# A change to a kernel

A Trainium2 kernel in raw Bass. Each change is traced through the code before it is run; then its result is given, and at the end why.

## The inputs

From the reference program:

~~~python
D_MODEL = 1024
BATCH = 1
SEQ = 2048
DEPTH = 1
D_MIX = D_MODEL
POOL_WINDOWS = (2, 4, 8, 16)
N_POOL_GROUPS = len(POOL_WINDOWS)
POOL_WIDTH = D_MIX // 4
POOL_GROUP = POOL_WIDTH // N_POOL_GROUPS
DIFF_WIDTH = D_MIX // 2
DIFF_HEAD_DIM = 64
DIFF_HEADS = DIFF_WIDTH // (2 * DIFF_HEAD_DIM)
SB_WIDTH = D_MIX - POOL_WIDTH - DIFF_WIDTH
SB_HEAD_DIM = 64
SB_HEADS = SB_WIDTH // SB_HEAD_DIM
D_IN = POOL_WIDTH + 3 * DIFF_WIDTH + 3 * SB_WIDTH
D_FF = -(-(8 * D_MODEL) // (3 * 256)) * 256
Q_BLOCK = 128
EPS = 1e-6
_first_inputs = first_inputs
_narrow_inputs = first_inputs
CHUNK = 128
MIX_WIDTH = D_MODEL
GMLP_WIDTH = MIX_WIDTH // 2
GMLP_GROUP_DIM = 128
N_GMLP_GROUPS = GMLP_WIDTH // GMLP_GROUP_DIM
RET_WIDTH = MIX_WIDTH - GMLP_WIDTH
RET_HEAD_DIM = 128
N_RET_HEADS = RET_WIDTH // RET_HEAD_DIM
ROPE_THETA = 10000.0
PROJ_SIZES = [GMLP_WIDTH, GMLP_WIDTH, GMLP_WIDTH, RET_WIDTH, RET_WIDTH, RET_WIDTH, RET_WIDTH]
PROJ_WIDTH = sum(PROJ_SIZES)
def setup_inputs(seed=0):
    out = dict(first_inputs(seed))
    for name, value in second_inputs(seed + 1).items():
        if name != "x":
            out[name + "_2"] = value
    return out
def setup_inputs(seed=0):
    import zlib
    import numpy as np
    out = dict(_drawn_inputs(seed))
    spreads = {}
    factors = {'lam_q1': 8.0, 'g_pre_2': 2.8, 'ret_gn_g_2': 2.67}
    for name, (base, spread) in spreads.items():
        noise = np.random.default_rng([zlib.crc32(name.encode()), seed]).standard_normal(out[name].shape)
        drawn = base * np.exp(spread * noise) if base else spread * noise
        out[name] = __import__('jax').numpy.asarray(drawn.astype(out[name].dtype))
    for name, factor in factors.items():
        out[name] = (out[name] * factor).astype(out[name].dtype)
    return out
~~~

## The kernel

This version passes the check below. Parts that the changes do not touch are left out, as marked.

~~~python
import itertools
import math
from collections import deque
from contextlib import ExitStack
import numpy as np
import concourse.bass as bass
from concourse import mybir
F32 = mybir.dt.float32
FR = mybir.dt.float32r
I32 = mybir.dt.int32
BF = mybir.dt.bfloat16
ACT = mybir.ActivationFunctionType
ALU = mybir.AluOpType
AX = mybir.AxisListType.X
S = 2048
D = 1024
CT = 512
NC = S // CT
# ... lines 19 to 88 left out
class Ring:
    def __init__(self, n, held=()):
        self.held = [()] * n
        self.n = 0
        for i, h in enumerate(held):
            self.held[i] = tuple(h)
    def take(self, *freed):
        i = self.n % len(self.held)
        self.n += 1
        before, self.held[i] = self.held[i], freed
        return i, before
    def skip(self, n):
        self.n += n
    def all_held(self):
        return tuple(e for h in self.held for e in h)
def blocks_in():
    return [("u", 0, 0)] + [("q", 256 + 256 * i, i) for i in range(2)] + [("k", 768 + 256 * i, i) for i in range(2)] \
        + [("v", 1280 + 256 * i, i) for i in range(2)] + [("q", 1792, 2), ("k", 2048, 2), ("v", 2304, 2)]
def ffn_order():
    order = [("g", 0), ("u", 0)]
    for g in range(1, NG):
        order += [("g", g), ("d", g - 1), ("u", g)]
    return order + [("d", NG - 1)]
def mix_units():
    units = []
    for p in range(2):
        a, c = 2 * p, 2 * p + 1
        units.append(("g", p, [[(128 * a, 128), (512 + 128 * a, 128)], [(128 * c, 128), (512 + 128 * c, 128)], [(1024 + 256 * p, 256)]]))
    for h in range(4):
        o = 1536 + 128 * h
        units.append(("r", h, [[(o, 128), (o + 512, 128)], [(o + 1024, 128), (o + 1536, 128)]]))
    return [units[0], units[2], units[1], units[3], units[4], units[5]]
def blocks_chunk():
    r = [("w_out", "cols", [(256 * i, 256)]) for i in range(4)]
    for kind, g in ffn_order():
        r.append(("w_down", "rows", 256 * g) if kind == "d" else ("w_gate" if kind == "g" else "w_up", "cols", [(256 * g, 256)]))
    r += [("w_in_2", "cols", q) for unit in mix_units() for q in unit[2]]
    return r + [("w_out_2", "cols", [(256 * i, 256)]) for i in range(4)]
def softmax_cost(c, w):
    return (5.0 if c == 0 else 3.5) + 3.5 * w / 512
def sticks_cost(c, w):
    return (3.0 if c == 0 else 2.5) + 2.1 * w / 512
def attention_cost(c):
    widths = [CT if kb < c else 128 * qt + 128 for qt in range(4) for kb in range(c + 1)]
    return sum(4 * softmax_cost(c, w) + 4 * sticks_cost(c, w) for w in widths) + 20
def order_of_work():
    steps = []
    do = steps.append
    blocks = [("w_in", "cols", [(c0, 256)]) for _ in range(NC) for _, c0, _ in blocks_in()] + NC * blocks_chunk()
    wt = {"split": 0, "loaded": 0, "used": 0}
    wslot = [(), ()]
    proj_done, att_done = set(), set()
    pool_stored, att_stored = {}, {c: [] for c in range(NC)}
    kv_first = {}
    def rstd(stream, key, n, c0, width, after, src="ss"):
        do(("rstd", key, n, c0, width, tuple(after), src, tuple(used_rstd[stream])))
        del used_rstd[stream][:]
    used_rstd = {"proj": [], "att": []}
    def projections():
        bank = Ring(4)
        staged = Ring(4)
        mm = {"n": 0}
        late = []
        puts = []
        def put_later(step):
            if puts:
                do(puts.pop(0))
            if step:
                puts.append(step)
        def unit():
            mm["n"] += 1
            return mm["n"] - 1
        def flush(held=0):
            while late:
                late.pop(0)(held)
        def load_half():
            n = wt["loaded"]
            if n < 2 * len(blocks):
                do(("load_w", n, blocks[n // 2]))
                wt["loaded"] += 1
        def split_half():
            n = wt["split"]
            if n < 2 * len(blocks) and n // 2 <= wt["used"]:
                do(("split_w", n, wslot[(n // 2) % 2]))
                wt["split"] += 1
                load_half()
        def next_weights(ahead=True):
            w = wt["used"]
            while wt["split"] < 2 * w + 2:
                split_half()
            wt["used"] += 1
# ... lines 180 to 187 stand in the diff
                evs = None
                if evr:
                    evs = [evr.take(("xh", rd, g, k), ("xl", rd, g, k)) for k in (2 * kp, 2 * kp + 1)]
                do(("turn_x", rd, g, (2 * kp, 2 * kp + 1), b, before, made, kind, free, evs))
        def norm_scale(nm, c, g, engines, after=()):
            rstd("proj", (nm, c, g), 2, 2 * g, 1024, [("sq", nm, c, t) for t in (2 * g, 2 * g + 1)])
            for t in (2 * g, 2 * g + 1):
                do(("scale", nm, c, t, engines[t], (("rstd", nm, c, g),) + tuple(after)))
                used_rstd["proj"].append(("xs", nm, c, t))
        def scaled(nm, c, g):
            return tuple(("xs", nm, c, t) for t in (2 * g, 2 * g + 1))
        def f_block(w, rd, first, done):
            banks = []
            for f in range(2):
                u = unit()
                b, before = bank.take(done("frees", f, u, None))
                banks.append((u, b))
                if first:
                    do(("gemm_f", u, w, f, 0, range(8), b, before, rd))
                    yield 2.9
                else:
                    do(("gemm_f", u, w, f, None, range(4), b, before, rd))
                    yield 2.8
                    do(("gemm_f", u, w, f, None, range(4, 8), b, (), rd))
                    done("do", f, u, b)
                    if f == 0:
                        split_half()
                    yield 2.8
            if first:
                flush(2)
                split_half()
                for f, (u, b) in enumerate(banks):
                    do(("gemm_f", u, w, f, 1, range(8), b, (), rd))
# ... lines 221 to 227 stand in the diff
                for w, done in zip(ws, dones):
                    u = unit()
# ... lines 230 to 239 stand in the diff
        def gw_steps():
            for g in range(4):
                do(("load_gw", g, (("zero", 1),) if g == 0 else (("gws", g - 1), ("gwm", g - 1))))
                for _ in range(4):
                    yield
                b, before = bank.take(("gwm", g))
                do(("make_gw", g, b, before))
                yield
        def ada_steps():
            for na in range(26):
                if na < 24:
                    do(("load_ada", na // 3, na % 3, na))
                if na >= 2:
                    do(("ada", (na - 2) // 3, (na - 2) % 3, na - 2))
                yield
                yield
            b, before = bank.take(("modc",))
            do(("ada_cols", b, before))
            bb = [bank.take(("gpa", n)) for n in range(2)]
            do(("ada_rows", bb))
            kv_first[1] = (("gp", 1), ("gpm", 1))
            kv_first[2] = kv_first[3] = (("gp", 1), ("gpm", 1), ("modc",))
            yield
        do(("start",))
        for t in range(4):
            do(("load_x", "n1", 0, t, ()))
            if t < 2:
                do(("constants_first", t))
        for _ in range(3):
            load_half()
        do(("load_constants",))
        big_free = {0: (), 1: ()}
        ada = itertools.chain(ada_steps(), gw_steps())
        us_all = (("zero", 1),)
        for g in range(2):
            for t in (2 * g, 2 * g + 1):
                do(("square", "n1", 0, t, "xh", "xs", t, (("x", "n1", 0, t),)))
            norm_scale("n1", 0, g, MIXED)
        for c in range(NC):
            rd = ("n1", c)
            turn_round(rd, 0, scaled("n1", c, 0), "n1", big_free[0])
            late.append(lambda held, c=c, rd=rd, free=big_free[1]: turn_round(rd, 1, scaled("n1", c, 1), "n1", free, None, held))
            for nblk, (kind, c0, idx) in enumerate(blocks_in()):
                w = next_weights()
                if kind == "v":
                    def done(what, g, u, b):
                        if what == "frees":
                            return ("ql", u)
                        s, before = staged.take(("qst", u))
                        do(("store_v", c, u, b, s, before, 2 * idx, g))
                        put_later(("put_v", c, u, s, 2 * idx, g))
                    for cost in t_block([w], rd, [done]):
                        if nblk >= 1 and (c, nblk) >= (0, 4):
                            next(ada, None)
                        yield cost
                    us = mm["n"] - 2, mm["n"] - 1
                else:
                    def done(what, f, u, b):
                        nonlocal us_all
                        if what == "frees":
                            return ("uc", u) if kind == "u" else ("ql", u)
                        s, before = staged.take(("ust" if kind == "u" else "qst", u))
                        if kind == "u":
                            do(("store_u", c, u, b, s, before, f))
                            put_later(("put_u", c, u, s, f))
                            us_all = us_all + (("ust", u),)
                        else:
                            do(("store_qk", c, u, kind, b, s, before, 2 * idx + f))
                            put_later(("put_qk", c, u, kind, s, 2 * idx + f))
                    for cost in f_block(w, rd, nblk == 0, done):
                        if nblk >= 1 and (c, nblk) >= (0, 4):
                            next(ada, None)
                        yield cost
                if nblk == 0 and c == 0:
                    do(("constants",))
                if nblk == 1:
                    do(("pool_load", c, us_all, scaled("n1", c, 0) + scaled("n1", c, 1)))
                elif nblk in (2, 3):
                    do(("pool_sums", c, nblk - 2))
                elif nblk == 4:
                    for f in range(2):
                        b, before = bank.take(("po", c, f))
                        do(("pool_mix", c, f, b, before))
                elif nblk == 5:
                    do(("pool_store", c))
                    pool_stored[c] = (("pst", c),)
                    for t in range(4):
                        do(("load_x", "n1" if c < 3 else "y", (c + 1) % NC, t, (("pst", c), ("pm", c, 1))))
                elif nblk in (7, 8) and c < 3:
                    g = nblk - 7
                    for t in (2 * g, 2 * g + 1):
                        do(("square", "n1", c + 1, t, "xh", "xs", t, (("x", "n1", c + 1, t), ("xp", rd, 1, 7))))
                    norm_scale("n1", c + 1, g, MIXED)
            put_later(None)
            big_free = {0: (("mm", us[0]),), 1: (("mm", us[1]),)}
            proj_done.add(c)
            yield 0
        qk_staged = staged.all_held()
        y_free = {0: (("xp", ("n1", 3), 1, 7),), 1: (("xp", ("n1", 3), 1, 7),)}
        def load_y(c, g):
            do(("load_y", c, g, pool_stored[c] + tuple(att_stored[c]) + y_free[g]))
        gb_free = qk_staged
        rows_free = (("gps",),)
        yield "att", 0
        for g in range(2):
# ... lines 345 to 351 stand in the diff
                def done(what, g, u, b):
                    if what == "frees":
                        return ("res", u)
                    do(("add_out", c, u, b, g, 256 * i))
                    if i == 3:
                        for t in (2 * g, 2 * g + 1):
                            do(("square", "n2", c, t, "xh", "xs", t, (("res", u), ("xp", rd, g, 7))))
                        norm_scale("n2", c, g, MIXED)
# ... lines 360 to 368 stand in the diff
            gates = {s: (("xp", rd2, 1, 7),) for s in range(4)}
            made = {}
            for kind, g in ffn_order():
                w = next_weights()
                if kind == "g":
                    held = []
                    def done(what, f, u, b):
                        if what == "frees":
                            return ("sg", u)
                        held.append((u, b))
                        if f:
                            s = 2 * (g % 2)
                            do(("gate", c, held, s, gates[s] + gates[s + 1]))
                    yield from f_block(w, rd2, g == 0, done)
                elif kind == "u":
                    made[g] = ()
                    def done(what, f, u, b):
                        if what == "frees":
                            return ("up", u)
                        s = 2 * (g % 2) + f
                        do(("up", c, u, b, s, f, held[f][0], at_free))
                        gates[s] = (("ah", u), ("al", u))
                        made[g] += (("ah", u), ("al", u))
                    yield from f_block(w, rd2, False, done)
                    if g == NG - 1:
                        big_free = {0: (("mm", mm["n"] - 1),), 1: (("mm", mm["n"] - 1),)}
                else:
                    if g == NG - 2:
                        do(("load_row", "final_norm_g", c, rows_free))
                    ev_free = gb_free
                    for t in range(4):
                        for n in range(2):
                            u = unit()
                            b, before = bank.take(("res", u))
                            do(("gemm_d", u, w, t, n, b, before, made[g]))
                            do(("add_out", c, u, b, t, 512 * n, 512))
                            yield 1.4
                        if t == 1:
                            split_half()
                        if g == NG - 1:
                            free = tuple(e for h in gates.values() for e in h)
                            do(("weigh_row", c, t, (("res", u),) + free))
                            do(("square", "fin", c, t, "xh", "junk", t, (("res", u),) + junk_last))
                            do(("square", "pre", c, t, "xs", "junk", 4 + t, (("yw", c, t), ("sq", "fin", c, t))))
                            junk_last = (("sq", "pre", c, t),)
                            if t % 2:
                                gg = t // 2
                                do(("rstd_pair", c, gg, tuple(used_rstd["proj"])))
                                used_rstd["proj"] = []
                                for s in (t - 1, t):
                                    do(("scale", "pre", c, s, MIXED[s], (("rstd", "pre", c, gg),)))
                                    used_rstd["proj"].append(("xs", "pre", c, s))
                    at_free = (("mm", u),)
                    wslot[w % 2] = (("mm", u),)
            at_last = at_free
            evr = Ring(8, [ev_free] * 8)
            rd = ("pre", c)
            turn_round(rd, 0, scaled("pre", c, 0), "pre", big_free[0], evr)
            late.append(lambda held, rd=rd, free=big_free[1], evr=evr: turn_round(rd, 1, scaled("pre", c, 1), "pre", free, evr, held))
            for t in range(4):
                do(("final_norm", c, t))
                used_rstd["proj"].append(("fn", c, t))
            rows_free = (("fn", c, 3),)
            do(("load_tables", c, at_last + gb_free + junk_last))
            pb_held = [(("xp", rd, 0, 7),)] * 2 + [(("xp", rd, 1, 7),)] * 2
            pbn = 0
            small = Ring(12)
            all4 = bank
            bank = Ring(2, all4.held[0:2])
            turns, keys = Ring(1, all4.held[2:3]), Ring(1, all4.held[3:4])
            small_first = None
            yb_after = None
            ystores = []
            grow = Ring(2)
            pending = deque()
            tmp_after = ()
            def run():
                pending.popleft()()
            def take_small(*freed):
                i, before = small.take(*freed)
# ... lines 449 to 520 left out
            for kind, idx, req in mix_units():
                bufs, last = [], []
# ... lines 523 to 525 left out
                def taken(i):
# ... lines 527 to 529 left out
                    buf_after = pb_held[buf]
                    pb_held[buf] = None
                    bufs.append(buf)
                    last.append(None)
                    def done(what, g, u, b):
                        if what == "frees":
                            return ("pc", u)
                        do(("take_p", u, b, buf, g, buf_after))
                        last[i] = u
                    return done
                groups = [[0, 1]] + [[i] for i in range(2, len(req))] if not nun else [[i] for i in range(len(req))]
                for blk in groups:
                    ws, dones = [], []
                    for i in blk:
                        ws.append(next_weights(len(blk) == 1))
                        dones.append(taken(i))
                        pbn += 1
                    for cost in t_block(ws, rd, dones):
                        if small_first is None and count >= 4:
                            small_first = yb_after = evr.all_held() + gb_free
                        count += 1
                        want = nsteps * count // total
                        while nsteps - len(pending) < want:
                            run()
                        if not nun and count == 4:
                            do(("angles", c, at_last))
                        if not nun and count == 8:
                            do(("rotary_tables", c))
                            tmp_after = (("cs", c),)
                        yield cost
                while pending:
                    run()
                toks = [(("pc", u),) for u in last]
                pending.extend(gmlp_steps(idx, bufs, toks) if kind == "g" else ret_steps(idx, bufs, toks))
                nun += 1
            big_free = {0: (("mm", mm["n"] - 2),), 1: (("mm", mm["n"] - 1),)}
            rd = ("y2", c)
            yfr = tuple(pb_held[2]) + tuple(pb_held[3])
            do(("load_y2", c, 0, tuple(ystores) + yfr))
            def turn_y2(i, kp):
                b, before = bank.take(("xh", rd, i, 2 * kp + 1), ("xl", rd, i, 2 * kp), ("xl", rd, i, 2 * kp + 1))
                do(("turn_x", rd, i, (2 * kp, 2 * kp + 1), b, before, (("y2", c, i),), "y2", big_free[i], None))
            while pending:
                run()
                yield 0.6
                if len(pending) in (5, 4, 3):
                    turn_y2(0, 5 - len(pending))
                if len(pending) == 2:
                    b, before = bank.take(("xh", rd, 0, 6), ("xl", rd, 0, 6))
                    do(("turn_x", rd, 0, (6,), b, before, (("y2", c, 0),), "y2", big_free[0], None))
                    do(("load_y2", c, 1, (("xp", rd, 0, 6),)))
            for kp in range(3):
                turn_y2(1, kp)
            b, before = bank.take(("xh", rd, 1, 6), ("xl", rd, 1, 6))
            do(("turn_x", rd, 1, (6,), b, before, (("y2", c, 1),), "y2", big_free[1], None))
            for i in range(2):
                b, before = bank.take(("xh", rd, i, 7), ("xl", rd, i, 7))
                do(("turn_x", rd, i, (7,), b, before, (("ry", c, 3),), "y2b", big_free[i], None))
            y_free = {0: (("ry", c, 3),), 1: (("xp", rd, 1, 6),)}
            if c < NC - 1:
                yield "att", c + 1
                for g in range(2):
                    load_y(c + 1, g)
            do(("load_row", "gp", c, rows_free))
            bank = Ring(4, bank.held + turns.held + keys.held)
            o_free = small.all_held() + (("xp", rd, 1, 7), ("ry", c, 3)) + tuple(ystores)
            def out_taken(i):
                def done(what, g, u, b):
                    if what == "frees":
                        return ("oc", u)
                    do(("take_o", c, u, b, g, 256 * i, o_free))
                    if i == 3:
                        for t in (2 * g, 2 * g + 1):
                            do(("square", "out", c, t, "o", "junk", t, (("oc", u),)))
                        rstd("proj", ("out", c, g), 2, 2 * g, 1024, [("sq", "out", c, s) for s in (2 * g, 2 * g + 1)])
                        for s in (2 * g, 2 * g + 1):
                            do(("finish", c, s, g))
                            used_rstd["proj"].append(("fy", c, s))
                            if c < NC - 1:
                                do(("load_x", "y", c + 1, s, (("fz", c, s),)))
# ... lines 610 to 617 stand in the diff
        sring, tring, oring = Ring(2), Ring(1), Ring(1)
        pch = Ring(10)
        pt = Ring(2)
        ob_after = [(), ()]
        heads = [(c, j) for c in range(NC) for j in range(6)]
        tiles = [(c, j, qt) for c, j in heads for qt in range(4)]
        blocks_kv = [(c, j, kb) for c, j in heads for kb in (range(c + 1) if j < 4 else range(c, -1, -1))]
        loaded = {"k": 0, "v": 0, "q": 0}
        released = {"k": [], "v": [], "q": []}
        kslot, vslot, qslot = {}, {}, {}
        order = {"k": (kslot, blocks_kv, 4), "v": (vslot, blocks_kv, 4), "q": (qslot, tiles, 3)}
        xid = 0
        def load_ahead():
            more = True
            while more:
                more = False
                for what in "kqv":
                    slots, uses, n = order[what]
                    i = loaded[what]
                    if i >= len(uses) or uses[i][0] not in proj_done:
                        continue
                    if i >= n:
                        if i - n >= len(released[what]):
                            continue
                        after = (released[what][i - n],)
                    else:
                        after = kv_first[i] if what != "q" and i else ()
                    slots[uses[i]] = i % n
                    do(("load_" + what,) + uses[i] + (i % n, after))
                    loaded[what] += 1
                    more = True
        def finish_head(c, j):
            n = 4 if j < 4 else 8
            do(("head_square", c, j, ("o2", c, j, 3), tuple(used_rstd["att"])))
            ob_after[j % 2] = (("yst", c, j),)
            att_stored[c].append(("yst", c, j))
            def scale():
                do(("head_scale", c, j))
                used_rstd["att"].append(("fm", c, j))
            in_halves(1, lambda: rstd("att", ("hd", c, j), n, 8, 512 // n, [("hq", c, j)]))
            in_halves(2, scale)
        soon = deque()
        def in_halves(n, fn, first=False):
            while len(soon) < n:
                soon.append([])
            soon[n - 1].insert(0 if first else len(soon[n - 1]), fn)
        def half(cost):
            yield cost
            for fn in (soon.popleft() if soon else ()):
                fn()
        def step(kind, *a):
            return lambda: do((kind,) + a)
        def scores(c, x, r):
            b, before = sring.take(("ex", x["x"], r) if x["j"] < 4 else ("sz", x["x"], r))
            do(("scores", c, x["x"], r, x["j"], x["qt"], x["kb"], x["w"], kslot[c, x["j"], x["kb"]],
                qslot[c, x["j"], x["qt"]], b, before))
            if r:
                if x["qt"] == 3:
                    released["k"].append(("sc", x["x"], r))
                if x["last"]:
                    released["q"].append(("sc", x["x"], r))
                load_ahead()
            return b
        def weigh(c, x, r, en):
            o_before = ()
            if x["first"] and r == 0:
                _, o_before = oring.take(("o2", c, x["j"], x["qt"]))
            do(("pv", c, x["x"], r, x["j"], x["qt"], x["kb"], x["w"], x["s"], vslot[c, x["j"], x["kb"]], en, x["first"],
                x["last"], o_before))
            if r == 128 // en - 1:
                if x["qt"] == 3:
                    released["v"].append(("pv", x["x"], r))
                    load_ahead()
                if x["last"]:
                    (take_out(c, x, r, en) if c == 0 else in_halves(1, lambda: take_out(c, x, r, en), True))
        def take_out(c, x, r, en):
            do(("take_out", c, x["x"], r, x["j"], x["qt"], en, ob_after[x["j"] % 2]))
            if x["qt"] == 3:
                in_halves(1, lambda: finish_head(c, x["j"]))
        def turn(x, r, src, made):
            b, bbefore = tring.take(("tl", x["x"], r))
            x["s"], sbefore = pt.take(("pv", x["x"], r))
            do(("turn_p", x["x"], r, x["w"], src, made, bbefore))
            do(("split_p", x["x"], r, x["w"], x["s"], sbefore))
        yield "proj", 0
        load_ahead()
        yield 8.0
        m_after = {m: () for m in range(4)}
        for c in range(NC):
            yield "proj", c
# ... lines 708 to 711 left out
            def soft_exp(x, r):
# ... lines 713 to 716 left out
                if r and x["last"]:
                    do(("soft_factors", c, x["g"], m, nc, x["x"]))
                    in_halves(1, step("soft_finish", c, x["g"], m, nc))
            def combine(x):
                do(("combine", x["x"], c, x["g"], x["g"] % 4, x["kb"], x["w"], x["p"]))
                if x["last"]:
                    m_after[x["g"] % 4] = (("cmb", x["x"]),)
            for j in range(4):
                for qt in range(4):
                    for kb in range(nc):
                        x = dict(j=j, qt=qt, g=4 * j + qt, kb=kb, w=CT if kb < c else 128 * qt + 128, first=kb == 0,
                                 last=kb == c, x=xid, p=[], b=[])
                        xid += 1
                        m = x["g"] % 4
                        for r in range(2):
                            x["b"].append(scores(c, x, r))
                            do(("soft_max", x["x"], r, m, x["kb"], x["w"], x["b"][r], x["last"], m_after[m]))
# ... lines 734 to 739 left out
                            yield from half(softmax_cost(c, x["w"]) / 2)
            while any(soon):
                yield from half(0.8)
            aslot, cslot = Ring(7, pch.held[:7]), Ring(3, pch.held[7:])
# ... lines 744 to 751 left out
            for j in (4, 5):
                for qt in range(4):
                    for kb in range(nc)[::-1]:
                        for r in range(2):
                            x = dict(j=j, qt=qt, kb=kb, w=CT if kb < c else 128 * qt + 128, first=kb == c, last=kb == 0, x=xid, r=r)
# ... lines 757 to 763 left out
                            for _ in range(2):
                                yield from half(sticks_cost(c, x["w"]) / 2)
                        xid += 1
            while any(soon):
                yield from half(0.8)
            pch = Ring(10, aslot.held + cslot.held)
# ... lines 770 to 773 left out
    rate = sum(attention_cost(c) for c in range(NC)) / (3 * 112 + 3 * 625 - 95)
# ... lines 775 to 801 left out
def build(nc, I, const, out, scr):
    with ExitStack() as ctx:
# ... lines 804 to 922 left out
        def scale_col(kind, k):
            if kind == "y":
                return PSC[:, k:k + 1] if k < 2 else DGC if k < 6 else SGC
            return {"n1": G1C, "n2": G2C}[kind][:, k:k + 1]
# ... lines 927 to 929 left out
        def tensor_program(pe):
            on = Waits(pe, sig)
            def product(o, Ah, Al, Bh, Bl, first, last):
                pe.matmul(o, Ah, Bh, start=first, stop=False)
                pe.matmul(o, Ah, Bl, start=False, stop=False)
                return pe.matmul(o, Al, Bh, start=False, stop=last)
# ... lines 936 to 962 left out
            def gemm_d(u, w, t, n, b, before, made):
                for e in before + made:
# ... lines 965 to 971 left out
            def turn_x(rd, g, ks, b, before, made, kind, free, evs):
                for e in before + made:
# ... lines 974 to 1004 left out
            def turn_p(x, r, w, p, made, bbefore):
                on.wait_ge(*made)
# ... lines 1007 to 1012 left out
            def pv(c, x, r, j, qt, kb, w, s, vs, en, first, last, o_before):
# ... lines 1014 to 1022 left out
                for i in range(w // 128):
                    pe.matmul(o, hi[:, 128 * i:128 * i + 128], vv[:, i, :, e0:e0 + en], start=first and i == 0 and r == 0,
                              stop=False, skip_group_check=True)
                    m = pe.matmul(o[:, 0:en], lo[:, 128 * i:128 * i + 128], vv[:, i, 0, e0:e0 + en], start=False,
                                  stop=last and i == w // 128 - 1, skip_group_check=True)
# ... lines 1028 to 1065 left out
            def ret_scores(c, h, i, bufs, sm, s, b, before, made):
                for e in before + made:
# ... lines 1068 to 1094 left out
        def scalar_program(act):
# ... lines 1096 to 1141 left out
            def turn_x(rd, g, ks, b, before, made, kind, free, evs):
                for e in free:
# ... lines 1144 to 1225 left out
            def head_square(c, j, made, used):
                n = 4 if j < 4 else 8
                en = 512 // n
                on.wait_ge(*made)
# ... lines 1230 to 1238 left out
            def gate(c, held, s, before):
                for f, (u, b) in enumerate(held):
# ... lines 1241 to 1266 left out
            def gmlp_norm(c, g, gi, B, G, row, made):
                if gi:
                    return
                for e in made:
# ... lines 1271 to 1300 left out
        def vector_program(dve):
# ... lines 1302 to 1366 left out
            def turn_x(rd, g, ks, b, before, made, kind, free, evs):
# ... lines 1368 to 1403 left out
            def pool_load(c, u_stored, free):
                for e in free:
# ... lines 1406 to 1440 left out
            def soft_max(x, r, m, kb, w, b, last, m_after):
                on.wait_ge("sc", x, r)
                nm, _, _ = norm_cols(m, 4 * r + kb, 1)
                if last:
# ... lines 1445 to 1571 left out
            def angles(c, free):
                on.wait_ge("r2l", c)
                for e in free:
# ... lines 1575 to 1595 left out
            def stats4(tag, c, g, cols, made):
                for e in made:
# ... lines 1598 to 1603 left out
            def gmlp_stats(c, g, B, made):
                stats4("gmlp", c, g, lambda i: pbv(B)[:, i, 128:256], made)
            def ret_stats(c, h, bufs):
                stats4("ret", c, h, lambda i: pbv(bufs[0])[:, i, 0:128], (("rc", c, h, 3),))
            def gmlp_norm(c, g, gi, B, G, row, made):
# ... lines 1609 to 1646 left out
            def ret_scores(c, h, i, bufs, sm, s, b, before, made):
# ... lines 1648 to 1690 left out
        def gpsimd_program(pool):
# ... lines 1692 to 1696 left out
            def turn_x(rd, g, ks, b, before, made, kind, free, evs):
# ... lines 1698 to 1738 left out
        def sync_program(sp):
# ... lines 1740 to 1785 left out
            def pool_load(c, u_stored, free):
# ... lines 1787 to 1791 left out
                for e in u_stored + free:
# ... lines 1793 to 1865 left out
            def store_yu(c, made, c0):
                on.wait_ge(*made)
# ... lines 1868 to 1910 left out
def kernel(**inputs):
    import concourse.bacc as bacc
    from concourse.bass_utils import run_bass_kernel_spmd
# ... lines 1914 to 1923 left out
    for name, shape in (("QS", [6, 16, 64, 2, 2, 128]), ("KS", [6, NC, 128, 2, CT]), ("VS", [6, NC, 128, 4, 2, 128]),
# ... lines 1925 to 1929 left out
~~~

## The check

Each version is built for the chip and then run in the instruction-level simulator with its race detector on. The run must end, and the outputs must be finite and agree with the reference within bounds. A version can fail by a data race, a semaphore race, a deadlock, NaN or inf, wrong values, a read of memory that it has not written, or a refusal by the build. The simulator fills memory that was never written with NaN and refuses most reads of bytes that still belong to an earlier tile.

## Change 1, to the kernel above

~~~diff
--- before.py
+++ after.py
@@ -180,8 +180,8 @@
             if ahead:
                 split_half()
             return w
-        def turn_round(rd, g, made, kind, free, evr=None, held=0):
-            for kp in range(4):
+        def turn_round(rd, g, made, kind, free, evr=None, held=0, kps=range(4)):
+            for kp in kps:
                 if kp == 2:
                     bank.skip(held)
                 b, before = bank.take(("xh", rd, g, 2 * kp + 1), ("xl", rd, g, 2 * kp), ("xl", rd, g, 2 * kp + 1))
@@ -221,7 +221,7 @@
                     done("do", f, u, b)
                     yield 2.9
             wslot[w % 2] = (("mm", banks[1][0]),)
-        def t_block(ws, rd, dones):
+        def t_block(ws, rd, dones, ahead=None):
             for g in range(2):
                 if g:
                     flush()
@@ -230,10 +230,15 @@
                     b, before = bank.take(done("frees", g, u, None))
                     for v in range(2):
                         do(("gemm_t", u, w, g, v, b, before if v == 0 else (), rd))
+                        last = ahead and g and w == ws[-1]
+                        if last and not v:
+                            ahead(range(3))
                         if v:
                             if g:
                                 wslot[w % 2] = (("mm", u),)
                             done("do", g, u, b)
+                            if last:
+                                ahead((3,))
                             if g or len(ws) == 1:
                                 split_half()
                         yield 2.9
@@ -345,7 +350,8 @@
             load_y(0, g)
         for c in range(NC):
             rd = ("y", c)
-            turn_round(rd, 0, (("y", c, 0),), "y", big_free[0])
+            if c == 0:
+                turn_round(rd, 0, (("y", c, 0),), "y", big_free[0])
             late.append(lambda held, rd=rd, free=big_free[1]: turn_round(rd, 1, (("y", c, 1),), "y", free, None, held))
             rd2 = ("n2", c)
             def added(i):
@@ -360,9 +366,8 @@
                         big_free[g] = (("mm", u),)
                 return done
             yield from t_block([next_weights(False), next_weights(False)], rd, [added(0), added(1)])
-            for i in (2, 3):
-                yield from t_block([next_weights()], rd, [added(i)])
-            turn_round(rd2, 0, scaled("n2", c, 0), "n2", big_free[0])
+            yield from t_block([next_weights(False), next_weights(False)], rd, [added(2), added(3)],
+                               lambda kps: turn_round(rd2, 0, scaled("n2", c, 0), "n2", big_free[0], kps=kps))
             late.append(lambda held, free=big_free[1]: turn_round(rd2, 1, scaled("n2", c, 1), "n2", free, None, held))
             junk_last = gb_free
             at_free = gb_free
@@ -610,8 +615,8 @@
                         big_free[g] = (("mm", u),)
                 return done
             yield from t_block([next_weights(False), next_weights(False)], rd, [out_taken(0), out_taken(1)])
-            for i in (2, 3):
-                yield from t_block([next_weights()], rd, [out_taken(i)])
+            ahead = (lambda kps: turn_round(("y", c + 1), 0, (("y", c + 1, 0),), "y", big_free[0], kps=kps)) if c < NC - 1 else None
+            yield from t_block([next_weights(False), next_weights(False)], rd, [out_taken(2), out_taken(3)], ahead)
             rows_free = (("fy", c, 3),)
             gb_free = tuple(("out", c, t) for t in range(4)) + (("sq", "out", c, 3),)
     def attention():
~~~

### Trace

1. The hunks, in order.
   - `turn_round` gains `kps=range(4)`. It touches the four-bank PSUM ring and the turn steps of one half `g`.
   - `t_block` gains `ahead`. At `g == 1` on the last weight it calls `ahead(range(3))` after the `v == 0` gemm and `ahead((3,))` after `done`.
   - The turn of `("y", c)` half 0 at the top of the chunk loop stays only for `c == 0`.
   - Output blocks 2 and 3 of the first gemm become one two-weight block, and the turn of `("n2", c)` half 0 moves inside it.
   - The second output gemm gets the same pairing, with the turn of `("y", c + 1)` half 0 moved inside when `c < NC - 1`.

2. Does splitting `kps` lose or repeat a pair? `range(3)` gives kp 0, 1, 2 and `(3,)` gives kp 3, so k = 0..7 are each turned once. The `kp == 2` branch runs `bank.skip(held)` with held = 0, which moves nothing. The late call for half 1 still uses the default `range(4)` with held 2 from `flush(2)`. The callers in the mix units leave `ahead=None`, so `last` is None and neither call runs.

3. Which banks are taken? Name the units of the new block u0 (g0, i2), u1 (g0, i3), u2 (g1, i2), u3 (g1, i3). In the second gemm, `Ring(4, ...)` starts at 0. The first block takes slots 0..3 and the second takes u0..u3 on 0..3.
   - After u3's `v == 0` gemm, kp 0, 1, 2 take slots 0, 1, 2. Their `before` tokens are `("oc", u0)`, `("oc", u1)`, `("oc", u2)`.
   - u3's `v == 1` gemm then writes slot 3, which no turn has.
   - `done("do")` emits `take_o` for u3, and kp 3 takes slot 3 behind `("oc", u3)`.
   
   In the first gemm the starting slot may differ, but four consecutive takes still cover four distinct slots. The tokens there are `("res", u)`, and the argument is the same.

4. Could a turn hit a bank that another engine is reading? The Trainium skill's PSUM page says that a TensorE write beside a ScalarE or VectorE access in one bank and quadrant is a collision. Each turn takes the previous holder's free token, and `turn_x` on PE runs `for e in before + made`, whose header shows it iterating over both. The open bank of u3 lies apart from kp 0..2. A `first_mm` clear covers only its own bank, so the transposes between v = 0 and v = 1 leave u3's written-bits alone.

5. Who still reads half 0 of the turned operand when its replacement is written? The readers are the g = 0 gemms, the last being u1. `big_free[g] = (("mm", u),)` sits in `done`, under `if i == 3:`. At g = 0, i = 3 it gives `big_free[0] = (("mm", u1),)`. The lambda reads `big_free[0]` when called, after u1's `done`, so it sees this value and not one from the previous operand. u0 and the gemms of i = 0, 1 precede u1 on PE, and the TensorE page states that matmuls complete in program order. The g = 1 gemms u2 and u3 belong to half 1. The evacuating engines show `for e in free:` in ScalarE's `turn_x`; the bodies on the others are left out. The overwrite is ordered by the mm token of the true last reader.

6. Is the source of the early n2 turn complete? `made` is `scaled("n2", c, 0)`, which is `("xs", "n2", c, 0)` and `("xs", "n2", c, 1)`. Those steps are emitted by `norm_scale` inside `done` at g = 0, i = 3, before unit u2 begins. By then the half-0 columns 0, 256, 512 and 768 have all had their `add_out` emitted: i = 0, 1 in the first block, u0 and u1 in the second. The square waits `("res", u)` of u1 alone; that this covers u0's columns rests on `add_out` running on one ordered engine, and its body is left out. The i = 0 and i = 1 adds already alternate adjacent unit numbers, so adjacency is not new. Half 1's squares and scales write tiles t = 2 and 3, while the early turn reads tiles 0 and 1.

7. Is the y source of the next chunk ready? `load_y(c + 1, g)` is emitted for both halves before `load_row` and the output blocks, and the turn waits `("y", c + 1, 0)`. That load was already free to land before the output gemm, so its tile could not lawfully share bytes with `o` or the squares' `junk`; reading it earlier adds no writer. For c = 0..2 the early call supplies the turn, for c = 3 `ahead` is None, and c = 0's turn comes from the kept `if`. Thus y chunks 0, 1, 2, 3 are each turned once. The half-1 late entry is appended at the next chunk's start, with `big_free[1]` equal to u3's mm token. It is flushed at g = 1 of the first block, before half 1 is consumed.

8. Do two `next_weights(False)` calls overwrite a weight slot in use? Let the four weights be W..W+3, W even.
   - In the first block at g = 1, W finishes: `wslot[0]` becomes its mm token and one half of W+2 is split into slot 0.
   - After W+1, `wslot[1]` is set and the other half of W+2 is split into slot 0.
   - The next calls find W+2 split, then split both halves of W+3 behind `wslot[1]`, the mm token of W+1. The test `n // 2 <= wt["used"]` holds with used = W+3.
   - In the second block at g = 1, W+2's mm token goes into `wslot[0]` before half of W+4 is split, and the other half follows W+3.
   
   With W odd the slots swap. Each split emits one `load_half`, so the staging lead stays at three halves. `load_w`'s own waits are left out, but its sequence by n is unchanged.

9. Can the new order deadlock? The early turn on PE waits frees of u0..u2, the scales or the y load, all emitted earlier. Its evacuations wait transposes emitted in the same step. u3's `done` comes after and waits u3's `v == 1` gemm, which is emitted before it. kp 3 waits u3's free, emitted just before. None of these moved steps waits on a token produced later in emission order. For example, had kp 3 been in the first call it would have waited on `("res", u3)` from a later step; the split in two avoids that.

10. Does the interleaving of the attention stream shift? A pair of one-weight blocks yields 2 × 2 × 2 = 8 times 2.9; the two-weight block also yields 8 times 2.9. The `yield "att"` markers are unmoved. Placement of steps between yields moves, but cross-stream tokens keep their order. No tile or tensor is added, so space does not grow.

11. The riskiest new access is the evacuation of the early turn into half 0 while the output gemm still runs on half 1. The call-time `big_free[0]`, holding u1's mm token, closes it; the bank reuse closes through the 3 + 1 split. The remaining doubt is in omitted bodies, such as wait elision or the engine of `add_out` and `take_o`. The forecast is a pass.

Verdict before the run: it passes the check (chance of passing: 86 in 100).

### Result

The version passed the check.

## Why change 1 passed

A near version deadlocked:

~~~text
DeadlockException: Deadlock detected!
simulate(): machine quiescent with 38 timeline(s) still parked — deadlock:
  core 0 I-28843: parked on SemWait { wait: SyncWait { sync_type: semaphore, id: 100, ant_name: Some("x_turned"), wait_mode: sem_ge_imm, wait_value: Some(44), wait_reg: None }, receive_overhead_ns: 8 }
  core 0 I-36572: parked on SemWait { wait: SyncWait { sync_type: semaphore, id: 112, ant_name: Some("x_hi"), wait_mode: sem_ge_imm, wait_value: Some(88), wait_reg: None }, receive_overhead_ns: 7 }
[cut]
~~~

From that version to this one:

~~~diff
--- before.py
+++ after.py
@@ -231,10 +231,13 @@
                     for v in range(2):
                         do(("gemm_t", u, w, g, v, b, before if v == 0 else (), rd))
-                        if ahead and g and w == ws[-1]:
-                            ahead(range(3) if v == 0 else (3,))
+                        last = ahead and g and w == ws[-1]
+                        if last and not v:
+                            ahead(range(3))
                         if v:
                             if g:
                                 wslot[w % 2] = (("mm", u),)
                             done("do", g, u, b)
+                            if last:
+                                ahead((3,))
                             if g or len(ws) == 1:
                                 split_half()
~~~

The likeliest place to break was the last transpose pair. The new block's four units take all four PSUM banks, so kp 0 to 2 reuse the banks of u0 to u2, whose `done` steps are already emitted, while kp 3 reuses u3's bank. Its `before` is u3's own free token, `("res", u)` or `("oc", u)`, produced by the `add_out` or `take_o` that `done("do", g, u, b)` emits. The passing version calls `ahead((3,))` after that line.

The near version called `ahead(range(3) if v == 0 else (3,))` before `done`. PE then waited for u3's bank to be emptied. The evacuating engine had reached its `turn_x` step first, waited for transposes PE had not made, and could not reach the emptying step queued behind it. The message fits: one instruction parked on `x_turned` at 44, one on `x_hi` at 88. It names neither pair nor chunk, so placing them at this kp 3 is likely, not shown. The rule comes from the code: each engine's program follows emission order, so a token's producer must be emitted before a step that makes the same engine wait, through PE, on that token.

Half 0 is safe to overwrite because `big_free[0]` is read when the lambda runs and holds u1's matmul token.

The trace in hindsight. The forecast was right. Steps 3 and 9 decided it: kp 3 takes slot 3 behind `("oc", u3)`, and step 9 says the split "avoids that". Step 9 illustrated the cycle with kp 3 in the first call; the near version shows it also arises in the second call if that stands before `done`. The recount agrees: slots 0 to 3, eight yields either way, W+2 and W+3 split behind their slots' tokens. One sentence of step 2 is too broad: held 2 comes from `flush(2)` only where the late turn is flushed in `f_block`, as for n2; the late y turn is flushed by `flush()` in `t_block`, with held 0. The conclusion does not change, since both use the default `range(4)`. Steps 5, 6 and 8 rested partly on left-out lines: the evacuation bodies, the engine of `add_out`, and `load_w`'s waits. The pass settles those doubts for the simulator only; a chip run is not run.

To carry over. When work that reuses a ring of banks is moved inside the block that fills the ring, check for each take that the step freeing that bank is already emitted, above all for the block's last unit.
